# A change to a kernel

A Trainium2 kernel in raw Bass. Each change is traced through the code before it is run; then its result is given, and at the end why.

## The inputs

From the reference program:

~~~python
D_MODEL = 1024
BATCH = 1
SEQ = 1024
DEPTH = 1
N_MIXERS = 3
CHUNK = 64
Q_BLOCK = 128
RMS_EPS = 1e-6
LN_EPS = 1e-5
CONV_WIDTH = D_MODEL
CONV_K = 31
FOX_HEAD_DIM = 64
FOX_HEADS = D_MODEL // FOX_HEAD_DIM
FOX_WIDTH = FOX_HEADS * FOX_HEAD_DIM
SSM_WIDTH = D_MODEL
SSM_GROUP = 16
SSM_GROUPS = SSM_WIDTH // SSM_GROUP
SSM_STATE = 64
DT_MIN = 1e-3
DT_MAX = 1e-1
N_CONV_LAYERS = len(range(0, DEPTH, N_MIXERS))
N_FOX_LAYERS = len(range(1, DEPTH, N_MIXERS))
N_SSM_LAYERS = len(range(2, DEPTH, N_MIXERS))
kernel_name = "interleaved_conv_fox_s5_trunk"
~~~

The reference program's inputs, by name, type and shape:

~~~text
x: float32 [1, 1024, 1024]
norm_g: float32 [1, 1024]
a_w_in: float32 [1, 1024, 3072]
a_conv_w: float32 [1, 31, 1024]
a_conv_b: float32 [1, 1024]
a_ln_g: float32 [1, 1024]
a_ln_b: float32 [1, 1024]
a_w_out: float32 [1, 1024, 1024]
b_w_in: float32 [0, 1024, 4112]
b_f_bias: float32 [0, 16]
b_q_norm: float32 [0, 64]
b_k_norm: float32 [0, 64]
b_w_out: float32 [0, 1024, 1024]
c_w_in: float32 [0, 1024, 2048]
c_log_dt: float32 [0, 64]
c_a_re: float32 [0, 64, 64]
c_a_im: float32 [0, 64, 64]
c_b_re: float32 [0, 64, 64, 16]
c_b_im: float32 [0, 64, 64, 16]
c_c_re: float32 [0, 64, 16, 64]
c_c_im: float32 [0, 64, 16, 64]
c_d: float32 [0, 1024]
c_w_glu: float32 [0, 1024, 1024]
c_b_glu: float32 [0, 1024]
c_w_out: float32 [0, 1024, 1024]
~~~

## The kernel

This version passes the check below. Parts that the changes do not touch are left out, as marked.

~~~python
from contextlib import ExitStack
import concourse.bass as bass
from concourse import mybir
F32 = mybir.dt.float32
F32R = mybir.dt.float32r
U16 = mybir.dt.uint16
ALU = mybir.AluOpType
ACT = mybir.ActivationFunctionType
P = 128
HALF = 512
RMS_EPS = 1e-6
LN_EPS = 1e-5
STAGES = [("ab", 0), ("ab", 1), ("ab", 2), ("ab", 3), ("ab", 4), ("ab", 5), ("ab", 6), ("ab", 7),
          ("g", 0), ("g", 1), ("g", 2), ("g", 3), ("g", 4), ("g", 5), ("g", 6), ("g", 7)]
POOL_TILES = (1, 4)
VECTOR_TILES = (0, 2, 3, 5, 6, 7)
CHAINS = ("odd", "before", "sum")
ROUNDS = [(chain, k) for k in range(1, 16) for chain in CHAINS if (chain, k) != ("before", 15)]
SUM_LAG = 2
LAGGED = [(chain, k - SUM_LAG * (chain == "sum")) for k in range(1, 16 + SUM_LAG) for chain in CHAINS
          if 0 < k - SUM_LAG * (chain == "sum") < 15 + (chain != "before")]
LAGGED.insert(LAGGED.index(("odd", 15)) + 2, ("y_odd", 0))
SHARED_TILE = 7
POOL_TAPS = 11
SHARED = [step for step in LAGGED if step[0] == "odd" or step[0] == "sum" and step[1] < 15]
for n in range(14 - POOL_TAPS):
    SHARED.insert(len(SHARED) - 2 + n, ("before", POOL_TAPS + 1 + n))
SHARED += [("merge", 0), ("sum", 15), ("y_odd", 0), ("less", 0), ("y_even", 0)]
CROSSED = (0, 2, 1, 3, 5, 6, 4)
CROSS_AT = {(6, 1): 0, (9, 1): 2, (11, 1): 1, (13, 0): 3, (16, 0): 5, (18, 0): 6, (19, 0): 4}
# ... lines 31 to 38 stand in the diff
            10: (100, 100, 118), 11: (118, 124, 130), 12: (130, 130, 148), 13: (148, 154, 161),
            14: (161, 161, 177), 15: (177, 184, 190), 16: (190, 190, 208), 17: (208, 208, 225),
            18: (225, 225, 243), 19: (243, 243, 262), 20: (262, 262, 272), 21: (272, 272, 272),
            22: (272, 272, 272), 23: (272, 272, 272)}
FIRSTS_BY = {2: (0, 3), 3: (0, 3), 4: (3, 3), 5: (3, 3),
             6: (5, 6), 7: (6, 6), 8: (6, 6), 9: (8, 9),
             10: (9, 9), 11: (9, 9), 12: (11, 12), 13: (12, 12),
             14: (12, 12), 15: (12, 15), 16: (15, 15), 17: (15, 15),
             18: (16, 18), 19: (18, 18), 20: (18, 18), 21: (18, 18),
             22: (18, 18), 23: (18, 18)}
FIRST_AFTER = (0, 0, 0, 14, 14, 16, 35, 36, 38, 52, 53, 55, 74, 75, 77, 93, 94, 94)
PRODUCTS_BY = {2: (0, 0), 3: (0, 0), 4: (0, 7), 5: (10, 14),
               6: (16, 20), 7: (24, 27), 8: (30, 33), 9: (37, 41),
               10: (43, 47), 11: (47, 47), 12: (53, 56), 13: (60, 64),
               14: (67, 70), 15: (73, 77), 16: (79, 84), 17: (87, 91),
               18: (94, 96), 19: (100, 104), 20: (105, 105), 21: (105, 105),
               22: (105, 105), 23: (105, 105)}
W_LO_AT = {5: 0, 6: 0, 7: 4, 8: 11, 9: 17, 10: 24, 11: 30, 12: 38, 13: 44, 14: 47,
           15: 53, 16: 61, 17: 67, 18: 74, 19: 81, 20: 88, 21: 95, 22: 104, 23: 104}
BOTH_AT = ((0, 5), (0, 6), (11, 9), (24, 11), (38, 12), (47, 15), (61, 17), (74, 19))
HALF_ORDER = {0: (1, 0), 1: (1, 0), 4: (1, 0), 5: (1, 0)}
RAW_ORDER = ((0, 1), (0, 0), (1, 0))
ROW_ORDER = (4, 5, 6, 7, 0, 1, 2, 3)
ROWS_BEFORE = {1: (4,), 2: (5,), 3: (6,), 4: (7,)}
DIAGS_BEFORE = {4: (4, 5), 5: (6, 7)}
SPREAD_AT = {1: (0, 4), 0: (3, 0, 2)}
CK = 4
V_SOURCE = ((0, 0), (4, 0), (0, 0), (4, 1), (4, 1), (0, 1), (4, 0))
V_SLOT = ((0, 0), (4, 0), (0, 1), (4, 1), (0, 0), (4, 0), (0, 1))
V_SUM = {2: 0, 5: 1, 4: 2, 6: 3}
W_OPS = [("lo", 0, 0), ("lo", 0, 1), ("lo", 1, 0), ("lo", 1, 1),
         ("22-12", 2, 0), ("22-12", 2, 1), ("lo", 2, 0), ("lo", 2, 1), ("21-", 3, 0), ("21-", 3, 1),
         ("12-11", 5, 0), ("12-11", 5, 1), ("lo", 5, 0), ("lo", 5, 1), ("lo", 6, 0), ("lo", 6, 1)]
# ... lines 72 to 78 stand in the diff
         for part in (("22", "12") if (b, q) == (5, 3) else ADDS[b])]
POST = {post: n + 1 for n, post in enumerate(POSTS)}
EARLIER_ADD = {(b, part, q): max([n for b2, part2, q2 in POSTS if (part2, q2) == (part, min(q, 3))
                                  for n in [POST[b2, part2, q2]] if n < POST[b, part, q]], default=None)
               for b, part, q in POSTS}
FIRST_PIECES = 4
PIECE_BEFORE = {0: 0, 2: 1, 4: 2, 6: 3}
WARM_UPS = 11
def gated_conv_layer(nc, x, x_t, w_first, w_in, w_out, per_channel, identity, out):
    T, D = x.shape
    NT, KC = T // P, D // P
    HT = (per_channel.shape[1] // KC - 4) // 2
    PAD = HT - 1
    NH = T // HALF
    TPH = HALF // P
    UNITS = [m for kind, j in STAGES for m in ([("b", j), ("a", j)] if kind == "ab" else [("g", j)])]
    NU = len(UNITS)
    PART = {"a": 0, "b": 1, "g": 2}
# ... lines 97 to 115 left out
    with ctx:
        def sb(name, shape, dt=F32, into=ctx):
            return into.enter_context(nc.sbuf_tensor(name, shape, dt))
        def sem(name):
            return ctx.enter_context(nc.semaphore(name))
        sb("gap_before_x", [P, 96])
        nat = sb("nat", [P, NT, D])
        x_hi = sb("x_hi", [P, KC, T], F32R)
        x_lo = sb("x_lo", [P, KC, T], F32R)
        sgate = sb("sgate", [P, KC, T])
        raw = sb("raw", [P, 2, KC * P])
        chan = sb("chan", [P, KC * (2 * HT + 4)])
        ident = sb("ident", [P, P])
        ones = sb("ones", [P, P])
        mean_sq = sb("mean_sq", [P, NT])
        rms = sb("rms", [P, NT])
        half_neg = sb("half_neg", [P, NT])
        stats = sb("stats", [P, NT, KC // 2, 6])
        mean_var = sb("mean_var", [P, NT, 2])
        var_eps = sb("var_eps", [P, NT])
        rstd = sb("rstd", [P, NT])
        w_sum = sb("w_sum", [P, KC, HT])
        bias_twice = sb("bias_twice", [P, KC])
        norm_g, conv_b, ln_g, ln_b = (chan[:, KC * i:KC * (i + 1)] for i in range(4))
# ... lines 140 to 146 stand in the diff
            w_lo = sb("w_lo", [P, 3, KC, P], F32R, first)
            u = sb("u", [P, 4, 3, PAD + HALF], F32, first)
            prod = sb("prod", [P, 4, HALF], F32, first)
            rows = sb("rows", [P, NT, 2 * P], F32, first)
            odd_sum = sb("odd_sum", [P, HALF], F32, first)
            pool_before = sb("pool_before", [P, 1 + HALF], F32, first)
            pconv = sb("pconv", [P, 2, HALF], F32, first)
            ones_r = sb("ones_r", [P, P], F32R, first)
            diags = sb("diags", [P, 2, TPH, P], F32R, first)
        wb = {}
        for slot in (3, 0, 1, 2):
            if slot == 0:
# ... lines 159 to 164 stand in the diff
        ident_in = sem("ident_in")
        table_ready = sem("table_ready")
        xt_in = [[sem(f"xt_in{h}{k}") for k in range(KC)] for h in range(NH)]
        x_in = [sem(f"x_in{t}") for t in range(NT)]
        raw_in = [sem(f"raw_in{i}") for i in range(2)]
        x_sq_in = [sem(f"x_sq_in{t}") for t in range(NT)]
        sumsq_ready = sem("sumsq_ready")
        ones_ready = sem("ones_ready")
        ones_r_ready = sem("ones_r_ready")
        diag_ready = sem("diag_ready")
        diag_hi_ready = sem("diag_hi_ready")
        diag_lo_ready = sem("diag_lo_ready")
        rms_all_ready = sem("rms_all_ready")
        hn_ready = sem("hn_ready")
        xlo_pool = sem("xlo_pool")
        exponent_ready = sem("exponent_ready")
        pads_ready = sem("pads_ready")
        ms_ready = sem("ms_ready")
# ... lines 183 to 195 left out
        wlo_ready = sem("wlo_ready")
        unit_ready = {k: sem(f"{k}_ready") for k in "abg"}
        g_read = sem("g_read")
        sig_ready = sem("sig_ready")
        u_ready = sem("u_ready")
        taps_ready = sem("taps_ready")
        both_ready = sem("both_ready")
        firsts_ready = sem("firsts_ready")
        steps_done = sem("steps_done")
        prod_ready = sem("prod_ready")
        sums_done = sem("sums_done")
        planes_ready = sem("planes_ready")
        planes_in = sem("planes_in")
        halves_in = [sem(f"half_in{h}") for h in range(NH)]
        rows_joined = sem("rows_joined")
        planes_by_vector = sem("planes_by_vector")
        rows_by_vector = sem("rows_by_vector")
        stats_ready = sem("stats_ready")
# ... lines 214 to 219 stand in the diff
        y_centred = sem("y_centred")
        z_dve = sem("z_dve")
        z_pool = sem("z_pool")
        actv_ready = sem("actv_ready")
        v_ready = sem("v_ready")
        vhi_ready = sem("vhi_ready")
        vlo_ready = sem("vlo_ready")
        spare_in = [sem(f"spare_in{i}") for i in range(2)]
        wo_in = [[sem(f"wo_in{which}{i}") for i in range(2)] for which in "ab"]
        wb_hi = sem("wb_hi")
        wb_done = sem("wb_done")
        wb_late = sem("wb_late")
        vsum_ready = sem("vsum_ready")
        product_ready = sem("product_ready")
        post_done = sem("post_done")
        y_out = sem("y_out")
        def half_order(m):
            return HALF_ORDER.get(m, (0, 1))
        PASSES = [(0, 1), (1, 1), (0, 0), (1, 0), (2, 0), (3, 0), (2, 1), (3, 1)]
        PASSES += [(m, h) for m in range(4, NU) for h in half_order(m)]
# ... lines 240 to 243 left out
        LATE = [("unit", m, h) for m, h in PASSES if m >= NU - 2]
        for n, job in enumerate(LATE):
            TURN[job] = TURN[LATE[n % 2]]
        GATED = [("gated", k, h) for h in range(NH) for k in range(KC)]
        FREE = [bank for bank in range(4) if bank not in (TURN[LATE[0]], TURN[LATE[1]])]
        for n, job in enumerate(GATED):
            TURN[job] = FREE[n % 2]
        BANK, EARLIER, LAST = TURN, {}, {}
        for job in JOBS + GATED:
            EARLIER[job] = LAST.get(BANK[job])
            LAST[BANK[job]] = job
        CONV_ORDER = [*CROSSED, SHARED_TILE]
        ROWS_OF = {(j, h): NH * n + NH for n, j in enumerate(CROSSED) for h in range(NH)}
        ROWS_OF.update({(SHARED_TILE, h): NH * len(CROSSED) + h + 1 for h in range(NH)})
        DVE_SCALES = [(k, h) for h in range(NH) for k in range(KC) if k not in POOL_SCALES[h]]
        Z_COUNT = {(k, h): sum(len(POOL_SCALES[i]) for i in range(h)) + POOL_SCALES[h].index(k) + 1
                   for h in range(NH) for k in POOL_SCALES[h]}
        Z_COUNT.update({kh: n + 1 for n, kh in enumerate(DVE_SCALES)})
        LEFT = [BANK[LATE[2]], BANK[LATE[3]]]
        def y_half(k, h):
            return nat[:, k, :].rearrange("p (s n) -> p s n", s=2)[:, :, Q * h:Q * (h + 1)]
        def by_parity(columns):
            return columns.rearrange("p (s q) -> p s q", s=2)
        def y_part(j, parity):
# ... lines 268 to 273 stand in the diff
            if i == 0:
                return raw[:, "ba".index(which), :]
            return raw_late[:] if which == "b" else sig[:].rearrange("p s n -> p (s n)")
        def w_source(b, i):
            if b == 3:
                return spare[:, i, :]
            return w_raw("a" if b in W_IN_A else "b", i)
        def w_pair(b, i):
            return [part[:, 2 * i:2 * i + 2, :].rearrange("p k n -> p (k n)") for part in wb[b % 4]]
        def v_raw(b, k):
            k0, h = V_SOURCE[b]
            return sgate[:, k0 + k, half(h)]
        def v_pair(b, k):
            k0, h = V_SLOT[b]
            return x_hi[:, k0 + k, half(h)], x_lo[:, k0 + k, half(h)]
        def product_bank(b, q):
            if b == 6 and q >= TPH - 1:
                return acc[:, q - TPH + 1, 0:HALF // 2]
# ... lines 292 to 304 left out
        def vsum_count(b, k):
            return CK * V_SUM[b] + k + 1
        def out_part(part, t, cols=slice(0, HALF)):
            row, n = TPH * (part[0] == "2") + t, int(part[1]) - 1
            return nat[:, row, n * HALF + cols.start:n * HALF + cols.stop]
        def bank(job):
            return mm[:, BANK[job], :]
        def release(job):
            what, n, h = job
            if what == "unit":
                kind, j = UNITS[n]
                if kind == "b" and (j, h) in RAW_ORDER:
                    return sig_scaled, 3 * RAW_ORDER.index((j, h)) + 1
                if kind == "b":
                    return sig_ready, arrival(j, h) - len(RAW_ORDER)
                if kind == "a":
                    return u_ready, arrival(j, h)
                return g_read, NH * j + h + 1
# ... lines 323 to 326 left out
        def arrival(j, h):
            return NH * j + 1 + half_order(UNITS.index(("a", j))).index(h)
# ... lines 329 to 341 left out
        def nth(kind, m):
            return sum(k == kind for k, _ in UNITS[:m + 1])
# ... lines 344 to 368 left out
        def words_of_rows(side):
            return rows[:, :, side * P:(side + 1) * P].bitcast(U16).rearrange("p t (c s) -> p t c s", s=2)
# ... lines 371 to 381 left out
        def half_crossed(h, i):
            start = NT * h + TPH * i
# ... lines 384 to 388 left out
        def _(sp):
            def load_rows(t):
                sp.dma_start(sgate[:, t, :], x[t * P:(t + 1) * P, :]).then_inc(x_sq_in[t], 16)
            def load_columns(h, k):
                sp.dma_start(nat[:, k, half(h)], x_t[h, k]).then_inc(xt_in[h][k], 16)
            def load_weights(m):
                kind, j = UNITS[m]
                sp.dma_start(raw[:, m % 2, :], w_in[PART[kind], j]).then_inc(raw_in[m % 2], 16)
            def cross(j):
                n = CONV_ORDER.index(j)
                sp.wait_ge(planes_ready, 2 * (n + 1))
                if n > 0:
                    sp.wait_ge(rows_joined, NH * n)
                sp.dma_start_transpose(crossed(), planes()).then_inc(planes_in, 16)
            def cross_half(h):
                sp.wait_ge(planes_ready, 2 * len(CROSSED) + h + 1)
                sp.wait_ge(planes_by_vector, h + 1)
                sp.wait_ge(rows_joined, NH * len(CROSSED))
                sp.dma_start_transpose(crossed()[:, NT * h:NT * (h + 1), :], planes()[:, T * h:T * (h + 1)]).then_inc(halves_in[h], 16)
            def load_first_weights(i):
                sp.dma_start(first_raw(i), w_first[i]).then_inc(w_first_in[i], 16)
# ... lines 410 to 413 left out
            sp.dma_start(ident[:], identity).then_inc(ident_in, 16)
            for k in range(KC):
# ... lines 416 to 418 left out
                if k == 5:
                    sp.wait_ge(w_first_lo, FIRST_PIECES // 2)
                    load_weights(2)
                    sp.dma_start(chan[:, KC:], per_channel[:, KC:]).then_inc(chan_in, 16)
            for t in range(TPH):
                load_rows(t)
                if t == 2:
                    sp.wait_ge(w_first_lo, FIRST_PIECES)
                    load_weights(3)
            for m in range(4, NU):
                if m == 5:
                    sp.wait_ge(w3lo_ready, 1)
                else:
                    sp.wait_ge(wlo_ready, max(m - 4, 1))
                load_weights(m)
                if m in CROSS_AFTER:
                    cross(CROSS_AFTER[m])
            def load_w_out(which, i, n, kp):
                sp.dma_start(w_raw(which, i).rearrange("p (k n) -> p k n", k=2),
                             w_out[n, 2 * kp + i]).then_inc(wo_in["ab".index(which)][i], 16)
            def load_x(tiles):
                for t in tiles:
                    sp.wait_ge(actv_ready, KC + t + 1)
                    sp.dma_start(nat[:, t, :], x[t * P:(t + 1) * P, :]).then_inc(x_in[t], 16)
            def store(part, t, cols=slice(0, HALF)):
                row, n = TPH * (part[0] == "2") + t, int(part[1]) - 1
                sp.dma_start(out[row * P:(row + 1) * P, n * HALF + cols.start:n * HALF + cols.stop],
                             out_part(part, t, cols)).then_inc(y_out, 16)
            sp.wait_ge(wlo_ready, NU - 4)
# ... lines 448 to 459 stand in the diff
            for i in range(2):
                sp.wait_ge(wb_done, W_OP["lo", 1, i])
                load_w_out("a", i, 1, 1)
            load_x(range(2))
            for i in range(2):
                sp.wait_ge(wb_done, W_OP["22-12", 2, i])
                load_w_out("b", i, 0, 0)
            sp.wait_ge(unit_ready["g"], NH * KC)
            for i in range(2):
                sp.dma_start(spare[:, i, :].rearrange("p (k n) -> p k n", k=2), w_out[0, 2 + i]).then_inc(spare_in[i], 16)
            load_x(range(2, NT))
            for i in range(2):
                sp.wait_ge(wb_late, W_BY_VECTOR["+11", 4, i])
                load_w_out("b", i, 1, 0)
            for i in range(2):
                sp.wait_ge(wb_late, W_BY_VECTOR["lo", 4, i])
                load_w_out("a", i, 0, 0)
            for q in range(TPH):
                sp.wait_ge(post_done, POST[0, "11", q])
                store("11", q)
            for i in range(2):
                sp.wait_ge(wb_done, W_OP["12-11", 5, i])
                load_w_out("a", i, 1, 1)
            for q in range(TPH):
                sp.wait_ge(post_done, POST[4, "21", q])
                store("21", q)
            for q in range(TPH):
                sp.wait_ge(post_done, POST[5, "22", q])
                store("22", q)
            for q in range(TPH + 1):
                sp.wait_ge(post_done, POST[6, "12", q])
                store("12", min(q, TPH - 1), piece_columns(6, q))
            sp.wait_ge(y_out, 16 * (NH * NT + 1))
        @block.tensor
        def _(pe):
# ... lines 495 to 535 left out
            def project(m, h):
# ... lines 537 to 540 left out
                else:
                    pe.wait_ge(wlo_ready, m - 2)
                wait_bank(pe, ("unit", m, h))
                for k in range(KC):
                    if (m, k) == (2, KC // 2):
                        pe.wait_ge(wlo_ready, 1)
# ... lines 547 to 550 left out
                    if (m, h, k) in MEAN_SPREAD_AT:
                        spread_mean(MEAN_SPREAD_AT[m, h, k])
                    if (m, h, k) in RSTD_SPREAD_AT:
                        spread_rstd(RSTD_SPREAD_AT[m, h, k])
                    unit_terms(m, h, k)
            def spread_mean(h):
                pe.wait_ge(mv_ready, TPH * (h + 1))
                for i in range(TPH):
                    ins = nc.tensor.matmul(norm_spread(h, 0)[:, i * P:(i + 1) * P],
                                           mean_var[:, TPH * h + i, 0:1].to_broadcast([P, P]), ident[:],
                                           start=True, stop=True)
                ins.then_inc(mean_spread, 1)
            def spread_rstd(h):
                pe.wait_ge(rstd_ready, h + 1)
                for i in range(TPH):
                    t = TPH * h + i
                    ins = nc.tensor.matmul(norm_spread(h, 1)[:, i * P:(i + 1) * P],
                                           rstd[:, t:t + 1].to_broadcast([P, P]), ident[:], start=True, stop=True)
                ins.then_inc(rstd_spread, 1)
            def product_terms(b, q, k):
                k0, h = V_SLOT[b]
                rows = slice(h * HALF + min(q, TPH - 1) * P, h * HALF + (min(q, TPH - 1) + 1) * P)
                for i, (v, w) in enumerate(terms(x_hi, x_lo, *wb[b % 4])):
                    ins = nc.tensor.matmul(product_bank(b, q), v[:, k0 + k, rows], w[:, k, piece_columns(b, q)],
                                           start=(k == 0 and i == 0 and continued(b, q) is None),
                                           stop=(k == CK - 1 and i == 2),
                                           skip_group_check=continued(b, q) is not None)
                if k == CK - 1:
                    ins.then_inc(product_ready, 1)
            def wait_operands(b, k):
                pe.wait_ge(vlo_ready, CK * b + k + 1)
                if b in (3, 4):
                    pe.wait_ge(wb_late, W_BY_VECTOR["lo", b, k // 2])
                else:
                    pe.wait_ge(wb_done, W_OP["lo", b, k // 2])
            def read_norm(h, what):
                if what == 0:
                    pe.wait_ge(y_centred, KC * (h + 1))
                else:
                    pe.wait_ge(z_dve, Z_COUNT[max(kh for kh in DVE_SCALES if kh[1] == h)])
                    pe.wait_ge(rstd_copied, h + 1)
            def out_product(b):
                for q in range(TPH + (b == 6)):
# ... lines 594 to 606 left out
                    for k in range(CK):
# ... lines 608 to 620 left out
        def _(act):
# ... lines 622 to 626 left out
            def split_raw(h, k):
                act.wait_ge(xt_in[h][k], 16)
                nc.scalar.activation(x_hi[:, k, half(h)], nat[:, k, half(h)], ACT.Copy,
                                     scale=norm_g[:, k:k + 1]).then_inc(xhi_raw, 1)
            def split_first(i):
                act.wait_ge(w_first_in[i], 16)
                nc.scalar.activation(first_units(w_hi, i), first_raw_units(i), ACT.Copy).then_inc(w_first_hi, 1)
            def rms_diagonal(t):
                act.wait_ge(ident_in, 16)
                act.wait_ge(rms_ready, rms_count(t))
                nc.scalar.activation(diag(t), ident[:], ACT.Copy, scale=rms[:, t:t + 1]).then_inc(diag_ready, 1)
            def copy_rms(h):
                act.wait_ge(rms_all_ready, NH - h)
                nc.scalar.activation(pconv[:, h, :], rms_spread(h), ACT.Copy).then_inc(rms_copied, 1)
# ... lines 641 to 644 left out
            def split_x(h, k):
                act.wait_ge(hn_ready, col_order(h, k) + 1)
                act.wait_ge(unit_ready["a"], arrival(1 - h, h))
                nc.scalar.activation(x_hi[:, k, half(h)], nat[:, k, half(h)], ACT.Copy).then_inc(xhi_ready, 1)
            def split_w(m):
# ... lines 650 to 652 left out
                nc.scalar.activation(w_hi[:, m % 3, :, :].rearrange("p k n -> p (k n)"), raw[:, m % 2, :],
                                     ACT.Copy).then_inc(whi_ready, 1)
            def count_used(m):
                kind, _ = UNITS[m]
                act.wait_ge(unit_ready[kind], NH * nth(kind, m))
            def read_unit(m, h):
                kind, j = UNITS[m]
                act.wait_ge(unit_ready[kind], arrival(j, h) if kind == "b" else NH * (nth(kind, m) - 1) + h + 1)
                if kind == "b":
# ... lines 662 to 667 left out
            def first_tap(n):
                j, chain = FIRSTS[n]
                act.wait_ge(u_ready, NH * (j + 1))
# ... lines 671 to 673 left out
                if 2 <= use < 4:
                    act.wait_ge(hn_ready, NH * KC)
# ... lines 676 to 681 left out
            def product(n):
                j, chain, k = PRODUCTS[n]
                if k == 0:
                    act.wait_ge(u_ready, NH * (j + 1))
# ... lines 686 to 697 left out
            def split_w_out(b, i):
# ... lines 699 to 706 left out
                if b == 3:
                    count_used(NU - 1)
                if b > 3:
                    act.wait_ge(product_ready, product_count(b - 4, TPH - 1))
                nc.scalar.activation(w_pair(b, i)[0], w_source(b, i), ACT.Copy).then_inc(wb_hi, 1)
            def split_words(j):
# ... lines 713 to 716 left out
                for i in range(2):
                    nc.scalar.activation(
                        planes()[:, i * T:(i + 1) * T].rearrange("p (h s q) -> p h s q", h=NH, s=2),
                        words(nat[:, j, :])[:, :, i].rearrange("p (s h q) -> p h s q", h=NH, s=2),
                        ACT.Copy).then_inc(planes_ready, 1)
            def join_words(j):
                n = CONV_ORDER.index(j)
                pair, side = divmod(n, 2)
                act.wait_ge(planes_in, 16 * (n + 1))
                if pair:
                    act.wait_ge(stats_ready, NT * pair)
                for i in range(2):
                    nc.scalar.activation(words_of_rows(side)[:, :, :, i], crossed()[:, NT * i:NT * (i + 1), :],
                                         ACT.Copy).then_inc(rows_joined, 1)
            def split_half(h):
                act.wait_ge(steps_done, STEP_END[SHARED_TILE])
                nc.scalar.activation(half_plane(h, 0), half_words(h, 0), ACT.Copy).then_inc(planes_ready, 1)
            def join_half(h):
# ... lines 735 to 743 stand in the diff
                nc.scalar.activation(by_parity(bank(("gated", k, h))), y_half(k, h), ACT.Silu, scale=ln_g[:, k:k + 1],
                                     bias=ln_b[:, k:k + 1]).then_inc(actv_ready, 1)
            def split_v(b, k):
                if b in V_SUM:
                    act.wait_ge(vsum_ready, vsum_count(b, k))
                else:
                    k0, h = V_SOURCE[b]
                    act.wait_ge(v_ready, KC * h + k0 + k + 1)
                if b in (2, 3):
                    count_used(NU - 1)
                if b > 3:
                    act.wait_ge(product_ready, product_count(b - 4, TPH - 1))
                nc.scalar.activation(v_pair(b, k)[0], v_raw(b, k), ACT.Copy).then_inc(vhi_ready, 1)
            act.wait_ge(exponent_ready, 1)
            nc.scalar.activation(sig[:, 0, 0:1], half_neg[:, 0:1], ACT.Sigmoid).then_inc(table_ready, 1)
            split_first(0)
            act.wait_ge(norm_in, 16)
            for k in range(KC):
# ... lines 762 to 801 left out
            for m in range(2, NU):
                if 2 < m < NU - 3:
                    split_w(m + 2)
                if m == NU - 3:
                    for h in range(NH):
                        split_half(h)
                    split_w(m + 2)
                for i, h in enumerate(half_order(m)):
                    while made < PRODUCTS_BY[m][i] or begun < FIRSTS_BY[m][i]:
                        if begun < FIRSTS_BY[m][i] and (made == PRODUCTS_BY[m][i] or FIRST_AFTER[begun] <= made):
                            first_tap(begun)
                            begun += 1
                        else:
                            product(made)
                            made += 1
                    if (m, h) == (NU - 3, 1):
                        for of in range(NH):
                            join_half(of)
                        act.wait_ge(steps_done, len(STEPS))
# ... lines 821 to 838 stand in the diff
                        read_unit(m, h)
                    if m == NU - 3 and h == 1:
                        split_w_out(0, 1)
                        for i in range(2):
                            split_w_out(1, i)
                    if (m, h) in ROWS_AT:
                        join_words(ROWS_AT[m, h])
                    if (m, h) in CROSS_AT:
                        split_words(CROSS_AT[m, h])
            assert made == len(PRODUCTS) and begun == len(FIRSTS)
            for k in range(2):
                act_norm(k, 1)
            for k in range(CK):
                split_v(1, k)
            for i in range(2):
                split_w_out(2, i)
            for k in range(2, KC):
                act_norm(k, 1)
            for k in range(CK):
                split_v(2, k)
            for k in range(CK):
                split_v(3, k)
# ... lines 861 to 864 left out
            for k in range(CK):
                split_v(4, k)
            for b in (5, 6):
                for k in range(CK):
                    split_v(b, k)
# ... lines 870 to 872 left out
        def _(dve):
# ... lines 874 to 890 left out
            def make_hn(h, k):
                if k == 0:
                    dve.wait_ge(rms_copied, NH - h)
# ... lines 894 to 910 left out
            def scale_gate(j, h):
                dve.wait_ge(unit_ready["b"], arrival(j, h))
                dve.wait_ge(rms_copied, NH - h)
# ... lines 914 to 936 left out
            def step(n):
# ... lines 938 to 941 left out
                elif chain == "y_odd":
                    dve.wait_ge(steps_done, STEP[j, "odd", HT - 1])
                    dve.wait_ge(steps_done, STEP[(j, "merge", 0) if j == SHARED_TILE else (j, "before", HT - 2)])
                    if j == VECTOR_TILES[0]:
                        dve.wait_ge(xlo_pool, NH * KC)
                    ins = nc.vector.tensor_tensor(y_part(j, 1), chain_bank(j, "before"), odd_sum[:], ALU.add)
# ... lines 948 to 950 left out
                    ins = nc.vector.tensor_tensor(chain_bank(j, "before"), chain_bank(j, "before"),
                                                  pool_sum("before"), ALU.add)
# ... lines 953 to 964 left out
                    ins = nc.vector.scalar_tensor_tensor(dst, chain_in(j, chain, k), tap(j, chain, k),
                                                         chain_bank(j, chain), ALU.mult, ALU.add)
                ins.then_inc(steps_done, 1)
            def take_stats(g, tiles=range(NT)):
                dve.wait_ge(rows_joined, max(ROWS_OF[j, tiles[-1] // TPH] for j in CONV_ORDER[2 * g:2 * g + 2]))
                for t in tiles:
                    nc.vector.bn_stats(stats[:, t, g, :], rows[:, t, :]).then_inc(stats_ready, 1)
            def split_half(h):
                dve.wait_ge(steps_done, STEP_END[SHARED_TILE])
                dve.wait_ge(planes_in, 16 * len(CROSSED))
                nc.vector.tensor_copy(half_plane(h, 1), half_words(h, 1)).then_inc(planes_by_vector, 1)
            def join_half(h):
                dve.wait_ge(halves_in[h], 16)
                dve.wait_ge(stats_ready, NT * (KC // 2 - 1))
                nc.vector.tensor_copy(half_rows(h, 1), half_crossed(h, 1)).then_inc(rows_by_vector, 1)
            def moments(h):
                dve.wait_ge(stats_ready, NT * (KC // 2 - 1) + TPH * (h + 1))
                for t in range(TPH * h, TPH * (h + 1)):
# ... lines 983 to 989 stand in the diff
                dve.wait_ge(wo_in[1][i], 48)
                dve.wait_ge(wb_done, W_OP["lo", 2, i])
                nc.vector.tensor_tensor(w_raw("a", i), w_raw("a", i), w_raw("b", i), ALU.add).then_inc(wb_late, 1)
            def finish_wb_lo(b, i):
                dve.wait_ge(wb_hi, 2 * b + i + 1)
                hi, lo = w_pair(b, i)
                nc.vector.tensor_tensor(lo, w_source(b, i), hi.bitcast(F32), ALU.subtract).then_inc(wb_late, 1)
            def scale(k, h):
                if k in POOL_SCALES[h]:
                    return
                dve.wait_ge(rstd_copied, h + 1)
                dve.wait_ge(y_centred, KC * h + k + 1)
                nc.vector.tensor_tensor(y_half(k, h), y_half(k, h), by_parity(norm_spread(h, 1)),
                                        ALU.mult).then_inc(z_dve, 1)
            def gate(k, h):
                n = KC * h + k
                dve.wait_ge(actv_ready, n + 1)
                dve.wait_ge(g_read, NH * k + h + 1)
                nc.vector.tensor_tensor(sgate[:, k, half(h)], bank(("gated", k, h)), sgate[:, k, half(h)],
                                        ALU.mult).then_inc(v_ready, 1)
            def split_v(b, k):
                dve.wait_ge(vhi_ready, CK * b + k + 1)
                hi, lo = v_pair(b, k)
                nc.vector.tensor_tensor(lo, v_raw(b, k), hi.bitcast(F32), ALU.subtract).then_inc(vlo_ready, 1)
            def sum_v(b, k):
# ... lines 1015 to 1018 left out
                elif b == 5:
                    dve.wait_ge(v_ready, KC + CK + k + 1)
                    dve.wait_ge(vsum_ready, vsum_count(2, k))
                    operands = v_raw(5, k), v_raw(3, k), ALU.add
                elif b == 4:
                    dve.wait_ge(vlo_ready, 3 * CK + k + 1)
                    dve.wait_ge(vsum_ready, vsum_count(5, k))
                    operands = v_raw(3, k), v_raw(2, k), ALU.subtract
                else:
                    dve.wait_ge(vsum_ready, vsum_count(4, k))
                    dve.wait_ge(vlo_ready, CK + k + 1)
# ... lines 1030 to 1080 left out
            for m in range(2, NU):
                while done < STEPS_BY[m][0]:
                    step(done)
                    done += 1
                if m > 2 and UNITS[m - 1][0] == "a":
                    conv_in(m - 1, half_order(m - 1)[1])
                while done < STEPS_BY[m][1]:
                    step(done)
                    done += 1
                if UNITS[m][0] == "a" and m > 3:
                    conv_in(m, half_order(m)[0])
                while done < STEPS_BY[m][2]:
                    step(done)
                    done += 1
                for g in STATS_AT.get(m, []):
                    take_stats(g)
            assert done == len(STEPS)
            for h in range(NH):
                split_half(h)
            for h in range(NH):
                join_half(h)
# ... lines 1102 to 1107 stand in the diff
                scale(k, 0)
            gate(0, 0)
            gate(1, 0)
            for k in range(CK):
                centre(k, 1)
            gate(2, 0)
# ... lines 1114 to 1123 stand in the diff
                scale(k, 1)
            gate(0, 1)
            gate(1, 1)
            for k in range(CK):
                split_v(1, k)
            for k in range(2, KC):
                gate(k, 1)
            posts(1, (0,))
            for k in range(CK):
                sum_v(2, k)
            posts(1, (1,))
            for k in range(CK):
                split_v(2, k)
            for i in range(2):
                add_11(i)
            for k in range(CK):
                split_v(3, k)
            posts(1, (2, 3))
# ... lines 1142 to 1148 left out
            for k in range(CK):
                sum_v(5, k)
            posts(2, (3,))
            for k in range(CK):
                sum_v(4, k)
            for k in range(CK):
                split_v(4, k)
            posts(3)
            posts(4, (0,))
            for k in range(CK):
                split_v(5, k)
            posts(4, (1, 2))
            for k in range(CK):
                sum_v(6, k)
            for k in range(CK):
                split_v(6, k)
# ... lines 1165 to 1168 left out
        def _(pool):
            def inverse_deviation(h):
                part = slice(TPH * h, TPH * (h + 1))
                pool.wait_ge(mv_ready, TPH * (h + 1))
                nc.gpsimd.tensor_scalar(var_eps[:, part], mean_var[:, part, 1], 1.0, LN_EPS, ALU.mult,
                                        ALU.add).then_inc(veps_ready, 1)
                pool.wait_ge(veps_ready, h + 1)
                nc.gpsimd.tensor_tensor(rstd[:, part], var_eps[:, part], half_neg[:, part],
                                        ALU.pow).then_inc(rstd_ready, 1)
            def inverse_rms(tiles):
                part = slice(tiles[0], tiles[-1] + 1)
                done = rms_count(tiles[0])
                pool.wait_ge(sumsq_ready, ROW_ORDER.index(tiles[-1]) + 1)
                nc.gpsimd.tensor_scalar(mean_sq[:, part], mean_sq[:, part], 1.0 / D, RMS_EPS, ALU.mult,
                                        ALU.add).then_inc(ms_ready, 1)
                pool.wait_ge(ms_ready, done)
                nc.gpsimd.tensor_tensor(rms[:, part], mean_sq[:, part], half_neg[:, part],
                                        ALU.pow).then_inc(rms_ready, 1)
            def finish_x_lo(h, k):
                pool.wait_ge(xhi_ready, col_order(h, k) + 1)
                nc.gpsimd.tensor_tensor(x_lo[:, k, half(h)], nat[:, k, half(h)], x_hi[:, k, half(h)].bitcast(F32),
# ... lines 1190 to 1195 stand in the diff
                                            ALU.subtract).then_inc(w2lo_half_ready, 1)
                ks = slice(KC // 2 if m == 2 else 0, KC)
                nc.gpsimd.tensor_tensor(w_lo[:, m % 3, ks, :].rearrange("p k n -> p (k n)"), raw[:, m % 2, ks.start * P:],
                                        w_hi[:, m % 3, ks, :].rearrange("p k n -> p (k n)").bitcast(F32),
                                        ALU.subtract).then_inc(wlo_ready, 1)
            def scale(k, h):
                pool.wait_ge(rstd_copied, h + 1)
                pool.wait_ge(y_centred, KC * h + k + 1)
                nc.gpsimd.tensor_tensor(y_half(k, h), y_half(k, h), by_parity(rstd_row(h)), ALU.mult).then_inc(z_pool, 1)
            def w_out_op(what, b, i):
                source = w_source(b, i)
                if what == "lo":
                    pool.wait_ge(wb_hi, 2 * b + i + 1)
                    hi, lo = w_pair(b, i)
                    ins = nc.gpsimd.tensor_tensor(lo, source, hi.bitcast(F32), ALU.subtract)
                elif what == "22-12":
                    pool.wait_ge(wo_in[0][i], 32)
                    pool.wait_ge(wo_in[1][i], 32)
# ... lines 1214 to 1223 left out
            def add_lanes(j):
                pool.wait_ge(u_ready, NH * (j + 1))
# ... lines 1226 to 1249 left out
            for t in range(TPH, NT):
                inverse_rms((t,))
            pool.wait_ge(xlo_raw, NH * KC)
# ... lines 1253 to 1264 left out
            for n in range(len(SUMS) + 1):
                while due < NU and n >= W_LO_AT[due] or summed < KC and (n, due) >= BOTH_AT[summed]:
# ... lines 1267 to 1275 left out
            assert (due, summed) == (NU, KC)
            for h in range(NH):
# ... lines 1278 to 1285 left out
            for op in W_OPS[4:]:
                if op in W_PAUSES:
                    pool.wait_ge(vlo_ready, W_PAUSES[op])
                w_out_op(*op)
def kernel(**inputs):
# ... lines 1291 to 1296 left out
    T, D = x.shape
# ... lines 1298 to 1317 left out
    aps = [nc.dram_tensor(k, v.shape, F32, kind="ExternalInput").ap() for k, v in arrays.items()]
    out = nc.dram_tensor("y", [T, D], F32, kind="ExternalOutput").ap()
# ... lines 1320 to 1323 left out
~~~

## The check

Each version is built for the chip and then run in the instruction-level simulator with its race detector on. The run must end, and the outputs must be finite and agree with the reference within bounds. A version can fail by a data race, a semaphore race, a deadlock, NaN or inf, wrong values, a read of memory that it has not written, or a refusal by the build. The simulator fills memory that was never written with NaN and refuses most reads of bytes that still belong to an earlier tile.

## Change 1, to the kernel above

~~~diff
--- before.py
+++ after.py
@@ -31,8 +31,8 @@
 ROWS_AT = {(7, 0): 0, (10, 0): 2, (12, 0): 1, (13, 1): 3, (16, 1): 5, (18, 1): 6, (20, 0): 4}
 CROSS_AFTER = {10: 0, 13: 2, 15: 1, 16: 3, 19: 5, 21: 6, 23: 4}
 STATS_AT = {10: [0], 14: [1], 19: [2]}
-MEAN_SPREAD_AT = {(22, 1, 2): 0, (22, 1, 6): 1}
-RSTD_SPREAD_AT = {(22, 1, 4): 0, (23, 0, 0): 1}
+MEAN_SPREAD_AT = {(22, 1, 0): 0}
+RSTD_SPREAD_AT = {(22, 1, 3): 0}
 POOL_SCALES = {0: (1, 3, 5, 7), 1: ()}
 STEPS_BY = {2: (0, 0, 0), 3: (0, 0, 12), 4: (12, 12, 29), 5: (29, 35, 41),
             6: (41, 41, 59), 7: (59, 65, 71), 8: (71, 71, 87), 9: (87, 94, 100),
@@ -72,7 +72,7 @@
 W_OP = {op: n + 1 for n, op in enumerate(W_OPS)}
 W_BY_VECTOR = {("+11", 4, 0): 1, ("+11", 4, 1): 2, ("lo", 3, 0): 3, ("lo", 3, 1): 4, ("lo", 4, 0): 5, ("lo", 4, 1): 6}
 W_IN_A = (1, 2, 4, 6)
-W_PAUSES = {("22-12", 2, 0): CK, ("lo", 2, 0): 2 * CK, ("21-", 3, 0): 4 * CK, ("12-11", 5, 0): 5 * CK, ("lo", 5, 0): 6 * CK, ("lo", 6, 0): 7 * CK}
+W_PAUSES = {("22-12", 2, 0): CK, ("lo", 2, 0): 2 * CK, ("21-", 3, 0): 4 * CK, ("12-11", 5, 0): 5 * CK, ("lo", 6, 0): 7 * CK}
 CONTINUES = {3: 2, 4: 0, 6: 5}
 ADDS = (("11",), ("11",), ("22",), ("21",), ("21", "12", "22"), ("22",), ("12",))
 POSTS = [(b, part, q) for b in (1, 0, 2, 3, 4, 5, 6) for q in range(4 + (b == 6))
@@ -140,7 +140,8 @@
         w_even = chan[:, 4 * KC:KC * (4 + HT)].rearrange("p (j k) -> p j k", k=HT)
         w_odd = chan[:, KC * (4 + HT):KC * (4 + 2 * HT)].rearrange("p (j k) -> p j k", k=HT)
         sig = sb("sig", [P, 2, HALF])
-        sb("gap_before_w", [P, 96])
+        late_means = sb("late_means", [P, TPH])
+        sb("gap_before_w", [P, 88])
         first = ExitStack()
         with first:
             w_hi = sb("w_hi", [P, 3, KC, P], F32R, first)
@@ -159,6 +160,8 @@
                 spare = sb("spare", [P, 2, KC * P])
             wb[slot] = [sb(f"wb_{part}{slot}", [P, CK, HALF], F32R) for part in ("hi", "lo")]
         raw_late = sb("raw_late", [P, KC * P])
+        mean_dram = nc.dram_tensor("mean_of_tokens", [P * TPH], F32, kind="Internal").ap()
+        rstd_dram = nc.dram_tensor("rstd_of_tokens", [P * TPH], F32, kind="Internal").ap()
         acc = ctx.enter_context(nc.psum_tensor("acc", [P, 4, HALF], F32))
         mm = ctx.enter_context(nc.psum_tensor("mm", [P, 4, HALF], F32))
         chan_in = sem("chan_in")
@@ -214,6 +217,12 @@
         mv_ready = sem("mv_ready")
         veps_ready = sem("veps_ready")
         rstd_ready = sem("rstd_ready")
+        means_gathered = sem("means_gathered")
+        mean_stored = sem("mean_stored")
+        mean_row_in = sem("mean_row_in")
+        mean_copied = sem("mean_copied")
+        rstd_stored = sem("rstd_stored")
+        rstd_row_in = sem("rstd_row_in")
         mean_spread = sem("mean_spread")
         rstd_spread = sem("rstd_spread")
         rstd_copied = sem("rstd_copied")
@@ -268,6 +277,12 @@
             return nat[:, j, parity * HALF:(parity + 1) * HALF]
         def norm_spread(h, what):
             return acc[:, 2 * h + what, :]
+        def mean_row():
+            return rows[:, 4:6, :].rearrange("p t c -> p (t c)")
+        def by_token(row):
+            return row.rearrange("p (q t) -> p t q", t=TPH)
+        def by_tile(row):
+            return row.rearrange("p (t q) -> p t q", t=TPH)
         def rstd_row(h):
             return rows[:, 2 * h:2 * h + 2, :].rearrange("p t c -> p (t c)")
         def w_raw(which, i):
@@ -448,12 +463,20 @@
             load_w_out("b", 0, 0, 0)
             for h in range(NH):
                 cross_half(h)
-            sp.wait_ge(wlo_ready, NU - 3)
-            load_w_out("a", 0, 0, 1)
             sp.wait_ge(steps_done, len(STEPS))
             sp.wait_ge(sums_done, len(SUMS))
             load_w_out("b", 1, 0, 0)
+            sp.wait_ge(wlo_ready, NU - 3)
+            load_w_out("a", 0, 0, 1)
             load_w_out("a", 1, 0, 1)
+            sp.wait_ge(means_gathered, 1)
+            sp.dma_start(mean_dram.rearrange("(p t) -> p t", t=TPH), late_means[:]).then_inc(mean_stored, 16)
+            sp.wait_ge(mean_stored, 16)
+            sp.dma_start(mean_row(), mean_dram.partition_broadcast(P)).then_inc(mean_row_in, 16)
+            sp.wait_ge(rstd_ready, NH)
+            sp.dma_start(rstd_dram.rearrange("(p t) -> p t", t=TPH), rstd[:, TPH:NT]).then_inc(rstd_stored, 16)
+            sp.wait_ge(rstd_stored, 16)
+            sp.dma_start(rstd_row(1), rstd_dram.partition_broadcast(P)).then_inc(rstd_row_in, 16)
             for i in range(2):
                 sp.wait_ge(wb_done, W_OP["lo", 0, i])
                 load_w_out("b", i, 1, 0)
@@ -735,9 +758,15 @@
                 act.wait_ge(halves_in[h], 16)
                 act.wait_ge(stats_ready, NT * (KC // 2 - 1))
                 nc.scalar.activation(half_rows(h, 0), half_crossed(h, 0), ACT.Copy).then_inc(rows_joined, 1)
-            def copy_rstd(h):
-                act.wait_ge(rstd_spread, h + 1)
-                nc.scalar.activation(rstd_row(h), norm_spread(h, 1), ACT.Copy).then_inc(rstd_copied, 1)
+            def copy_mean_row():
+                act.wait_ge(mean_row_in, 16)
+                nc.scalar.activation(by_tile(norm_spread(1, 0)), by_token(mean_row()), ACT.Copy).then_inc(mean_copied, 1)
+            def copy_rstd_row():
+                act.wait_ge(rstd_row_in, 16)
+                nc.scalar.activation(by_tile(norm_spread(1, 1)), by_token(rstd_row(1)), ACT.Copy).then_inc(rstd_copied, 1)
+            def copy_rstd():
+                act.wait_ge(rstd_spread, 1)
+                nc.scalar.activation(rstd_row(0), norm_spread(0, 1), ACT.Copy).then_inc(rstd_copied, 1)
             def act_norm(k, h):
                 act.wait_ge(z_pool if k in POOL_SCALES[h] else z_dve, Z_COUNT[k, h])
                 wait_bank(act, ("gated", k, h))
@@ -821,18 +850,19 @@
                         act.wait_ge(sums_done, len(SUMS))
                         split_w_out(0, 0)
                     if (m, h) == (NU - 2, 1):
-                        copy_rstd(0)
+                        copy_rstd()
+                        copy_mean_row()
                         for k in range(2):
                             act_norm(k, 0)
                     if (m, h) == (NU - 1, 0):
                         for k in range(2, 4):
                             act_norm(k, 0)
-                        copy_rstd(1)
+                        copy_rstd_row()
                         for k in range(4, 6):
                             act_norm(k, 0)
-                    if (m, h) == (NU - 1, 1):
                         for k in range(CK):
                             split_v(0, k)
+                    if (m, h) == (NU - 1, 1):
                         act_norm(6, 0)
                         act_norm(7, 0)
                     if UNITS[m][0] != "a" and m > 2:
@@ -983,7 +1013,10 @@
                     nc.vector.bn_aggr(mean_var[:, t, :],
                                       stats[:, t, :, :].rearrange("p g s -> p (g s)")).then_inc(mv_ready, 1)
             def centre(k, h):
-                dve.wait_ge(mean_spread, h + 1)
+                if h == 0:
+                    dve.wait_ge(mean_spread, 1)
+                else:
+                    dve.wait_ge(mean_copied, 1)
                 nc.vector.tensor_tensor(y_half(k, h), y_half(k, h), by_parity(norm_spread(h, 0)),
                                         ALU.subtract).then_inc(y_centred, 1)
             def add_11(i):
@@ -1102,6 +1135,8 @@
                 dve.wait_ge(rows_by_vector, h + 1)
                 take_stats(KC // 2 - 1, range(TPH * h, TPH * (h + 1)))
                 moments(h)
+            dve.wait_ge(mv_ready, NT)
+            nc.vector.tensor_copy(late_means[:], mean_var[:, TPH:NT, 0]).then_inc(means_gathered, 1)
             for k in range(KC):
                 centre(k, 0)
             for k in range(KC):
@@ -1114,10 +1149,10 @@
             gate(3, 0)
             for k in range(CK):
                 scale(k, 1)
+            for k in range(CK):
+                split_v(0, k)
             for k in range(CK, KC):
                 centre(k, 1)
-            for k in range(CK):
-                split_v(0, k)
             for k in range(CK):
                 gate(CK + k, 0)
             for k in range(CK, KC):
@@ -1190,6 +1225,8 @@
                                         ALU.subtract).then_inc(xlo_pool, 1)
             def finish_w_lo(m):
                 pool.wait_ge(whi_ready, m - 1)
+                if m == NU - 1:
+                    pool.wait_ge(rows_by_vector, 1)
                 if m == 2:
                     nc.gpsimd.tensor_tensor(w_lo[:, 2, 0:KC // 2, :].rearrange("p k n -> p (k n)"), raw[:, 0, 0:HALF],
                                             w_hi[:, 2, 0:KC // 2, :].rearrange("p k n -> p (k n)").bitcast(F32),
~~~

### Trace

1. The diff in order:
   - The spread tables drop half 1, and half 0 moves to (22,1,0) and (22,1,3).
   - `W_PAUSES` loses ("lo",5,0).
   - SBUF gains `late_means` [128,4], and the gap shrinks to 88 words.
   - Two internal DRAM rows of 512 words and six semaphores are added.
   - The helpers `mean_row` (rows 4:6), `by_token` and `by_tile` are added.
   - SP swaps the `b1`/`a0` loads and adds four DMAs.
   - ACT gains `copy_mean_row` and `copy_rstd_row` (acc banks 2 and 3), and `split_v(0,k)` moves from (23,1) to (23,0).
   - DVE `centre(k,1)` waits on `mean_copied`, a gather copy is added, and `split_v(0)` moves before the later centres.
   - Pool `finish_w_lo(23)` waits on `rows_by_vector` 1.

2. Space. The old gap is 384 B. The new pair is 16 + 352 = 368 B, or 384 B if the 16 is padded to 32. No growth follows.

3. Does the DRAM route keep token order? The store `"(p t) -> p t"` puts partition p, tile t at 4p+t. The broadcast row holds that order. `by_token` reads index 4q+t as [t,q], and `by_tile` writes 128t+q. Token q of tile t lands at column 128t+q, as the matmul spread did: t=0,q=0 at 0; t=1,q=5 reads 21 and writes 133; t=3,q=127 reads 511 and writes 511. ScalarE may read SBUF and write fp32 PSUM. The values agree.

4. Are the DMA reads ordered after the DMA writes? `sp.wait_ge(mean_stored, 16)` and `sp.wait_ge(rstd_stored, 16)` precede the broadcasts. The Trainium skill's page on DMA says only the full increment of 16 means the data landed. Each semaphore serves one DMA, so no other increment can fill it.

5. Who else touches rows 4:6 and 2:4? `bn_stats` reads them. `moments` waits for all 32 `stats_ready`, `mv_ready` reaches 8, and then `means_gathered` follows. The DMA writes come after it. Pool reads only `rstd_row(0)`, rows 0:2, since `POOL_SCALES[1]` is empty.
   The `first` buffers are reused. With HT=16, rows start about 58080 B into that region, and `wb_hi2` spans 57344 to 65536, so it covers rows 0 to 6. `split_w_out(2,i)` runs after `act_norm(1,1)`, which waits `z_dve` for half 1. That waits `rstd_copied` 2 and `y_centred`, which waits `mean_copied`. Both row reads are finished by then.

6. Banks acc 2 and 3: ACT writes them after `mean_row_in` and `rstd_row_in`, both after all DVE steps. DVE reads bank 2 after `mean_copied` and bank 3 after `rstd_copied` 2. Meanwhile half 0 uses banks 0 and 1. `read_norm(1,0)` waits `y_centred` 16 and `read_norm(1,1)` waits `z_dve` and `rstd_copied` 2. No bank overlap shows.

7. Can Pool's new wait close a cycle? `rows_by_vector` 1 needs `halves_in[0]`, hence SP `cross_half(0)`. SP before that needs `wlo_ready` NU-4 = 20, which is `finish_w_lo(22)`, one job earlier on Pool.
   Would sums remain behind the wait? Steps total 272 = 5·47 + 37. Products total 105 = 2·47 + 11, so the sums fit 47 + 47 + 10 = 104, equal to `W_LO_AT[23]`. The wait then falls after the last sum. `SUMS` itself is left out, but these counts agree. `split_half` on ACT precedes `split_w(23)`. No cycle is found.

8. SP swap: `b1` goes to `raw_late` after `steps_done` and `sums_done`. `a0` goes to raw slot 1 after `wlo_ready` 21, and `a1` to sig after all three waits. The same guards hold. SP then waits `rstd_ready` 2; Pool's `inverse_deviation(1)` needs `mv_ready` 8, which DVE gives without SP. Pool lines in that loop are left out.

9. The removed pause: `w_out_op("lo",5,i)` still waits `wb_hi` 11 and 12. `split_w_out(5)` waits `product_count(1, 3)`, so slot 1 has been read by TensorE before. The pause was not needed for this slot.

10. Progress of the norm stage: ACT at (22,1) does `copy_rstd`, `copy_mean_row`, norms 0 and 1. At (23,0) it does norms 2 and 3, `copy_rstd_row`, norms 4 and 5, then `split_v(0,0..3)`. Norms 4 and 5 need gates 2 and 3, which DVE issues before `scale(0,1)`. DVE `split_v(0,k)` then waits `vhi_ready` 1 to 4, which ACT supplies. No deadlock.

11. What does the moved `split_v(0,k)` overwrite? `V_SLOT[0] = (0,0)`, so `v_pair(0,k)` is `x_hi[:, k, half(0)]` and `x_lo[:, k, half(0)]`, k = 0..3. These are the moving operands of `unit_terms(m, 0, k)`. The last unit to read half 0 is m = 23, h = 0; `half_order(23)` is the default (0,1).

12. Is TensorE's pass (23,0) known to be finished? In the old order the split was in the (23,1) block, after `read_unit(23,0)`, which waits `unit_ready["g"]` ≥ 2·7+0+1 = 15. Now the split stands in the (23,0) block, above `if UNITS[m][0] != "a" and m > 2: read_unit(m, h)`. ACT's latest unit wait is (22,1), count 14.

13. Do its own waits cover it? For b = 0: `act.wait_ge(v_ready, KC * h + k0 + k + 1)` gives 1, 2, 3, 4. `count_used(NU - 1)` applies only to b in (2,3), and the product wait only to b > 3. `v_ready` 4 comes from gates 0..3 of half 0, which wait `g_read` ≤ 7 and `actv_ready` ≤ 4. None depends on pass (23,0).

14. Could another wait order it? The gated banks are `FREE`, which excludes both banks of LATE, so `wait_bank` in norms 0..5 never waits for pass (23,0). `rstd_spread` 1 comes from (22,1,3). `rstd_row_in` depends on SP, which waits `rstd_ready`, `means_gathered` and `wlo_ready`; the last only enables unit 23. `unit_ready["g"]` 16 on SP comes later. The DVE split writing `x_lo` waits only `vhi_ready`, so it has the same gap. Pool's left-out loop feeds `z_pool` and `rstd_ready`; its printed functions carry no unit wait.

15. The Trainium architecture page states that engines run in parallel and synchronize only through semaphores. TensorE reading `x_hi[:, 0:4, half(0)]` for unit 23 and ScalarE writing it are therefore unordered on every schedule, even if timing usually places the read first.

16. Weighing: the DRAM row layout, reuse of rows and Pool's wait all close. The open fault is the write after read on `x_hi` and `x_lo` half 0 from the early `split_v(0,k)`. The forecast is that the race detector reports it before any value comparison.

Verdict before the run: it fails with a data race (chance of passing: 10 in 100).

### Result

The version failed with a data race.

~~~text
RaceCondition: Single-core race (core 0)
WRITE(x_hi) without proper synchronization with prior op READ(x_hi) which is PE instruction #1132, but this WRITE is only synchronized with PE instructions through #1129.
Prior Instruction I-1591 :  PE Matmult out=[dt.float32@mm_set:[[2048, 128], [1, 512]]] in=[dt.float32r@x_hi_set:[[8192, 128], [1, 512]], dt.float32r@w_lo_set+2048:[[3072, 128], [1, 128]]] start_tensor_calc=False stop_tensor_calc=False tile_size=(128, 128) tile_position=(0, 0) 
Current Instruction I-2702 : ACT Activation wait:S[v_ready]>=1 out=[dt.float32r@x_hi_set:[[8192, 128], [1, 512]]] in=[dt.float32@sgate_set:[[8192, 128], [1, 512]], 0, 1, 0] func=ActivationFunctionType.Copy  update:S[vhi_ready]++1
~~~

## Trying a fix

Step 12 found it: I-1591 (PE #1132) still reads `x_hi` in pass (23,0), while I-2702, `split_v(0, 0)`, waits only for `v_ready` >= 1 and knows PE through #1129. The move above `read_unit(23, 0)` did it; the splits must follow that wait, which covers DVE's `x_lo` writes through `vhi_ready`.

~~~diff
--- before.py
+++ after.py
@@ -861,7 +861,7 @@
                         for k in range(4, 6):
                             act_norm(k, 0)
+                    if (m, h) == (NU - 1, 1):
                         for k in range(CK):
                             split_v(0, k)
-                    if (m, h) == (NU - 1, 1):
                         act_norm(6, 0)
                         act_norm(7, 0)
~~~

`read_unit(23, 0)` waits for `unit_ready["g"]` >= 15, so both split writes then follow every read of half 0. Counts and space stay as they are. DVE keeps its earlier `split_v(0)`, which now waits for that pass; gates 2 and 3 precede it and feed norms 4 and 5, so no cycle shows. The remaining risk is a second fault in the DRAM rows, the reused `rows` bytes or left-out lines. Chance of passing: 85 in 100.

The patched version passed the check.

The run confirms that the count of 15 closes the race on `x_hi` and `x_lo`; it was not run on a chip. The lines in which TensorE raises `unit_ready` are left out; that 15 marks the end of pass (23,0) is inferred from the printed waits, and the run agrees. The patch cures the fault and keeps the rest of the change, including DVE's earlier `split_v(0)`. It gives up ACT's splits ahead of `read_unit(23, 0)`. A wait for `unit_ready["g"]` at 15 inside `split_v` for b = 0 could serve as well, but was not tried.

## Why change 1 failed

The code and the message give the rule: an overwrite of bytes that another engine reads needs a wait implying that the last reader finished. Before the change, the split's place after `read_unit(23, 0)` supplied it, and no wait inside `split_v` did. A chip is exposed too: the Trainium skill's architecture page says engines synchronize only through semaphores. A late PE pass would multiply overwritten operands (not run).

The trace in hindsight. The verdict was right. Steps 11 to 14 decided it: the slot, the missing count 15 against the held 14, and the `v_ready` waits that do not depend on pass (23,0). Step 8's "without SP" is too strong: DVE's `mv_ready` 8 needs `halves_in`, which SP's own `cross_half` supplies. SP issues those transposes before it waits `rstd_ready`, so no cycle follows. Its "The same guards hold" is not exact either: `b1` no longer follows the wait for `wlo_ready` 21. Its target `raw_late` is not a buffer that `finish_w_lo` reads or writes, so that loss is harmless. Step 7 inferred the length of `SUMS` from other counts, and step 14 judged Pool's norm work from printed functions only, its loop being left out, as is the body of `wait_bank`. The patched version keeps the DRAM rows, the load swap, the dropped pause and Pool's new wait, so the check raised nothing against them together; none was tested alone, and that settles nothing about a chip.

To carry over. When an instruction that overwrites bytes another engine reads moves earlier in its engine's order, list the waits it used to follow and check that those left still imply the last earlier read of those bytes has finished.
